# A change to a kernel

A Trainium2 kernel in Tile for eight cores. Each change is traced through the code before it is run; then its result is given, and at the end why.

## The inputs

From the reference program:

~~~python
D_MODEL = 1024
BATCH = 1
SEQ = 512
DEPTH = 2
N_META = 16
N_A = DEPTH // 2
N_B = DEPTH - N_A
N_HEADS = 8
HEAD_DIM = D_MODEL // N_HEADS
D_FF = 2816
CONV_WIDTH = 3
BLOCK = 128
PAD = (-N_META) % BLOCK
LN_EPS = 1e-5
DEEPNORM_ALPHA = (2 * DEPTH) ** 0.25
DEEPNORM_BETA = (8 * DEPTH) ** -0.25
NEG_INF = -1e30
kernel_name = "yoco_shortconv_fox_macaron_deepnorm"
_drawn_inputs = setup_float32
def setup_float32(seed: int = 0) -> dict:
    key = jax.random.key(0)
    ks = jax.random.split(key, 20)
    f32 = jnp.float32
    def nrm(k, shape, scale):
        return jax.random.normal(k, shape, f32) * scale
    d_s = D_MODEL ** -0.5
    f_s = D_FF ** -0.5
    x = nrm(ks[0], (BATCH, SEQ, D_MODEL), 1.0)
    meta = nrm(ks[1], (N_META, D_MODEL), 1.0)
    ffn1_wg = nrm(ks[2], (DEPTH, D_MODEL, D_FF), d_s)
    ffn1_wu = nrm(ks[3], (DEPTH, D_MODEL, D_FF), d_s)
    ffn1_wd = nrm(ks[4], (DEPTH, D_FF, D_MODEL), f_s * DEEPNORM_BETA)
    ffn2_wg = nrm(ks[5], (DEPTH, D_MODEL, D_FF), d_s)
    ffn2_wu = nrm(ks[6], (DEPTH, D_MODEL, D_FF), d_s)
    ffn2_wd = nrm(ks[7], (DEPTH, D_FF, D_MODEL), f_s * DEEPNORM_BETA)
    ln_gain = 1.0 + nrm(ks[8], (DEPTH, 3, D_MODEL), 0.02)
    ln_bias = nrm(ks[9], (DEPTH, 3, D_MODEL), 0.02)
    conv_w_in = nrm(ks[10], (N_A, D_MODEL, 3 * D_MODEL), d_s)
    conv_w = nrm(ks[11], (N_A, CONV_WIDTH, D_MODEL), CONV_WIDTH ** -0.5)
    conv_w_out = nrm(ks[12], (N_A, D_MODEL, D_MODEL), d_s * DEEPNORM_BETA)
    w_k = nrm(ks[13], (D_MODEL, D_MODEL), d_s)
    w_v = nrm(ks[14], (D_MODEL, D_MODEL), d_s * DEEPNORM_BETA)
    w_f = nrm(ks[15], (D_MODEL, N_HEADS), d_s * 0.5)
    kv_w = jnp.concatenate([w_k, w_v, w_f], axis=1)
    f_bias = 3.0 + nrm(ks[16], (N_HEADS,), 0.5)
    attn_w_q = nrm(ks[17], (N_B, D_MODEL, D_MODEL), d_s)
    attn_w_o = nrm(ks[18], (N_B, D_MODEL, D_MODEL), d_s * DEEPNORM_BETA)
    return {"x": x, "meta": meta,
            "ffn1_wg": ffn1_wg, "ffn1_wu": ffn1_wu, "ffn1_wd": ffn1_wd,
            "ffn2_wg": ffn2_wg, "ffn2_wu": ffn2_wu, "ffn2_wd": ffn2_wd,
            "ln_gain": ln_gain, "ln_bias": ln_bias,
            "conv_w_in": conv_w_in, "conv_w": conv_w, "conv_w_out": conv_w_out,
            "kv_w": kv_w, "f_bias": f_bias,
            "attn_w_q": attn_w_q, "attn_w_o": attn_w_o}
def setup_float32(seed=0):
    import zlib
    import numpy as np
    out = dict(_drawn_inputs(seed))
    spreads = {}
    factors = {'meta': 10.935, 'f_bias': 26.624, 'attn_w_q': 2.986}
    for name, (base, spread) in spreads.items():
        noise = np.random.default_rng([zlib.crc32(name.encode()), seed]).standard_normal(out[name].shape)
        drawn = base * np.exp(spread * noise) if base else spread * noise
        out[name] = __import__('jax').numpy.asarray(drawn.astype(out[name].dtype))
    for name, factor in factors.items():
        out[name] = (out[name] * factor).astype(out[name].dtype)
    return out
def setup_inputs():
    return {k: jnp.asarray(v).astype(jnp.bfloat16) for k, v in setup_float32(0).items()}
~~~

## The kernel

This version passes the check below.

~~~python
from concourse import mybir
import concourse.bass as bass
from concourse.masks import make_identity, make_causal_mask
CORES = ("core_a", "core_b", "hbm")
def input_shard_spec():
    return {
        "ffn1_wg": (None, None, CORES),
        "ffn1_wu": (None, None, CORES),
        "ffn1_wd": (None, CORES, None),
        "ffn2_wg": (None, None, CORES),
        "ffn2_wu": (None, None, CORES),
        "ffn2_wd": (None, CORES, None),
        "conv_w": (None, None, CORES),
        "conv_w_out": (None, CORES, None),
        "attn_w_q": (None, None, CORES),
        "attn_w_o": (None, CORES, None),
        "f_bias": (CORES,),
    }
GROUPS = [list(range(8))]
ALPHA = 4.0 ** 0.25
EPS = 1e-5
FT = ((0, 128), (128, 128), (256, 96))
SEED = -1.8343391965361263e-20
C3, CA, CB, CC = -0.31380043, 2.525840348338506, -1.675495131029699, 2.764005295886142
DG = ((0, 3), (3, 6), (6, 8))
NCH = 4
T0 = (0, 144, 272, 400)
NS = (144, 128, 128, 128)
NT0 = (18, 16, 16, 16)
KT = [(0, 16), (16, 144), (144, 272), (272, 400), (400, 528)]
BANKS = {"mm": 5, "ln": 2, "tr": 1}
LOAD_START = 15.0
LOAD_DUTY = 0.42
WARM = 0.0
NSEMS = 12
def PS(li, c):
    return (li, c) != (5, 3)
def RS(li, c):
    return False
def PR(li, c):
    return -(li * 4 + c)
class Plan:
    COLL = (0.65, 0.35)
    def __init__(self):
        self.ops = []
        self.last_w = {}
        self.readers = {}
        self.cur = 0
    def bank(self, kind):
        return {"kind": kind, "ops": [], "tile": None}
    def op(self, eng, dur, fn, r=(), w=(), b=(), prio=None, table=None, release=0.0, kind=None):
        i = len(self.ops)
        deps = set()
        for k in r:
            deps |= self.last_w.get(k, set())
            self.readers.setdefault(k, set()).add(i)
        for k in w:
            deps |= self.last_w.get(k, set()) | self.readers.get(k, set())
            self.last_w[k] = {i}
            self.readers[k] = set()
        deps.discard(i)
        for x in b:
            x["ops"].append(i)
        engs = (eng,) if isinstance(eng, str) else eng
        self.ops.append(dict(i=i, engs=engs, dur=dur, fn=fn, deps=deps, b=b, prio=self.cur if prio is None else prio, table=table, release=release, kind=kind, w=list(w)))
        return i
    @staticmethod
    def lat(a, e, b):
        if a["kind"] == "coll":
            return Plan.COLL[1]
        if a["kind"] == "rs":
            return 2.9
        if a["kind"] == "load":
            return 1.0
        if b["kind"] == "rs":
            return 0.25
        pre = Plan.COLL[0] if b["kind"] == "coll" else 0.15
        if e == "PE":
            return 0.0 if "PE" in b["engs"] else 0.2
        return pre
    def schedule(self):
        ops = self.ops
        n = len(ops)
        succ = [[] for _ in range(n)]
        for o in ops:
            for d in o["deps"]:
                succ[d].append(o["i"])
        tail = [0.0] * n
        for o in reversed(ops):
            i = o["i"]
            tail[i] = o["dur"] + max([Plan.lat(o, o["engs"][0], ops[s]) + tail[s] for s in succ[i]], default=0.0)
        pending = [len(o["deps"]) for o in ops]
        ready = [o["release"] for o in ops]
        free = {"PE": 0.0, "DVE": 0.0, "ACT": 0.0, "POOL": 0.0, "DMA": 0.0, "NET": 0.0}
        table = None
        slots = {k: [0.0] * c for k, c in BANKS.items()}
        left = {}
        cand = set(o["i"] for o in ops if not o["deps"])
        end = [0.0] * n
        start = [0.0] * n
        placed = [None] * n
        def alloc_at(o):
            t = 0.0
            for x in o["b"]:
                if "slot" not in x:
                    f = [s for s in slots[x["kind"]] if s is not None]
                    if not f:
                        return None
                    t = max(t, min(f))
            return t
        done = 0
        while done < n:
            opts = []
            for i in cand:
                o = ops[i]
                a = alloc_at(o)
                if a is None:
                    continue
                for e in o["engs"]:
                    t = max(ready[i], free[e], a)
                    opts.append((t, e, i))
            assert opts, "no operation can run"
            t0 = min(t for t, _, _ in opts)
            best = min((x for x in opts if x[0] <= t0 + 1e-9), key=lambda x: (-ops[x[2]]["prio"], -tail[x[2]], x[2]))
            t, e, i = best
            o = ops[i]
            cand.discard(i)
            dur = o["dur"]
            if e == "ACT" and o["table"] is not None and table not in o["table"]:
                table = o["table"][0]
                dur += 1.3
            for x in o["b"]:
                if "slot" not in x:
                    s = min((s for s in range(len(slots[x["kind"]])) if slots[x["kind"]][s] is not None), key=lambda s: slots[x["kind"]][s])
                    x["slot"] = s
                    slots[x["kind"]][s] = None
                    x["left"] = len(x["ops"])
                    x["end"] = 0.0
            start[i], end[i], placed[i] = t, t + dur, e
            free[e] = t + dur
            for x in o["b"]:
                x["left"] -= 1
                x["end"] = max(x["end"], t + dur + 0.2)
                if x["left"] == 0:
                    slots[x["kind"]][x["slot"]] = x["end"]
            for s in succ[i]:
                pending[s] -= 1
                ready[s] = max(ready[s], end[i] + Plan.lat(o, e, ops[s]))
                if pending[s] == 0:
                    cand.add(s)
            done += 1
        self.start, self.end, self.placed = start, end, placed
        return sorted(range(n), key=lambda i: (start[i], i))
def kernel(tc, ins, outs):
    nc = tc.nc
    bf = mybir.dt.bfloat16
    f32 = mybir.dt.float32
    i32 = mybir.dt.int32
    A = mybir.ActivationFunctionType
    Op = mybir.AluOpType
    X = mybir.AxisListType.X
    V = nc.vector
    S = nc.scalar
    G = nc.gpsimd
    out = outs[0]
    class PE:
        last = None
        def matmul(self, *a, **k):
            self.last = nc.tensor.matmul(*a, **k)
        def transpose(self, *a, **k):
            self.last = nc.tensor.transpose(*a, **k)
    T = PE()
    SYNC = mybir.DependencyInfo(mybir.DependencyClass.Sync, mybir.DependencyReason.DATA)
    RSQ = (
        (3, 2, SEED, 2, Op.mult, Op.mult, ("r",), "r2"),
        (4, 3, SEED, 1, Op.mult, Op.mult, ("r2", "v"), "w"),
        (6, 4, CB, 4, Op.add, Op.mult, ("w",), "q"),
        (7, 4, -CA, 2, Op.add, Op.mult, ("w", "r"), "f"),
        (5, 6, CC, 7, Op.add, Op.mult, ("q", "f"), "rs"),
    )
    P = Plan()
    op = P.op
    def mmt(n, cols):
        return n * max(0.027, cols * 0.000514)
    def vt_(cols, rate=0.96):
        return 0.065 + cols / rate / 1000
    with (
        tc.tile_pool(name="w", bufs=1) as wp,
        tc.tile_pool(name="act", bufs=1) as ap,
        tc.tile_pool(name="ps", bufs=1, space=bass.MemoryType.PSUM) as pp,
    ):
        made = {}
        def at(shape, dt, name):
            if name not in made:
                made[name] = ap.tile(shape, dt, name=name)
            return made[name]
        banks = {k: [pp.tile([128, 8, 128], bf, name=f"tr{i}") if k == "tr" else pp.tile([128, 512], f32, name=f"{k}{i}") for i in range(c)]
                 for k, c in BANKS.items()}
        def B(x):
            return banks[x["kind"]][x["slot"]]
        pid = nc.sync.partition_id()
        pidg = nc.gpsimd.partition_id()
        def evac(dst, src, eng):
            if eng == "ACT":
                S.copy(dst, src)
            else:
                V.tensor_copy(dst, src)
        EV = ("ACT", "DVE")
        load_clock = [0.0]
        def load(key, us, dst, src, late=True):
            rel = 1.2
            if late:
                rel = LOAD_START + load_clock[0] / LOAD_DUTY
                load_clock[0] += us
            i = op("DMA", us, lambda e: nc.sync.dma_start(out=dst(), in_=src()), w=[key], kind="load", release=rel)
            P.ops[i]["prio"] = -100 - i / 1000
            P.ops[i]["late"] = late
        xs = wp.tile([128, 4, 1024], bf, name="xs")
        xm = wp.tile([16, 1024], bf, name="xm")
        lnp_raw = wp.tile([48, 2, 128], bf, name="lnp_raw")
        cw_raw = wp.tile([128, 3], bf, name="cw_raw")
        fb_raw = wp.tile([128, 1], bf, name="fb_raw")
        W = {}
        def load_w(name, l, cols, late=True, key=None):
            t = wp.tile([128, 8, cols], bf, name=f"{name}_{l}")
            src = lambda: ins[name][l].rearrange("(k p) f -> p k f", p=128)
            n = 2 if cols > 128 else 1
            for a in range(n):
                ks = slice(a * 8 // n, (a + 1) * 8 // n)
                load((name, l, a), cols * 8 / 1310 / n, lambda ks=ks: t[:, ks], lambda ks=ks: src()[:, ks], late)
            return t, [(name, l, a) for a in range(n)]
        def load_wd(name, l, late=True):
            t = wp.tile([128, 3, 1024], bf, name=f"{name}_{l}")
            load((name, l, 0), 1.58, lambda: t[:, 0:2], lambda: ins[name][l, 0:256].rearrange("(k p) d -> p k d", p=128), late)
            load((name, l, 1), 0.6, lambda: t[0:96, 2], lambda: ins[name][l, 256:352], late)
            return t, [(name, l, 0), (name, l, 1)]
        def load_cols(name, src, offs, tot):
            t = wp.tile([128, 8, tot], bf, name=name)
            b = 0
            for i, (o, n) in enumerate(offs):
                load((name, i), 1.46 if n > 1 else 0.45, lambda b=b, n=n: t[:, :, b:b + n],
                     lambda o=o, n=n: src.rearrange("(k p) c -> p k c", p=128)[:, :, bass.ds(pid * n + o, n)])
                b += n
            return t, [(name, i) for i in range(len(offs))]
        def load_row(name):
            t = wp.tile([128, 1024], bf, name="r_" + name)
            load((name, 0), 0.8, lambda: t[:], lambda: ins[name][0])
            return t, [(name, 0)]
        def xload(c):
            load(("xs", c), 0.78, lambda: xs[:, c], lambda: ins["x"][0, c * 128:(c + 1) * 128], False)
        load(("xm",), 0.09, lambda: xm[:], lambda: ins["meta"][:, :], False)
        xload(0)
        W["g", 0, 1] = load_w("ffn1_wg", 0, 352, False)
        xload(1)
        W["u", 0, 1] = load_w("ffn1_wu", 0, 352, False)
        load(("lnp0",), 0.07, lambda: lnp_raw[:, 0], lambda: ins["ln_gain"][:, :, :].rearrange("l s (k p) -> (l s k) p", p=128), False)
        load(("lnp1",), 0.07, lambda: lnp_raw[:, 1], lambda: ins["ln_bias"][:, :, :].rearrange("l s (k p) -> (l s k) p", p=128), False)
        xload(2)
        W["d", 0, 1] = load_wd("ffn1_wd", 0, False)
        xload(3)
        load(("cw_raw",), 0.17, lambda: cw_raw[:], lambda: ins["conv_w"][0].rearrange("j c -> c j"), False)
        load(("fb_raw",), 0.06, lambda: fb_raw[:], lambda: ins["f_bias"][None, :].to_broadcast([128, 1]), False)
        wcin, wcin_k = load_cols("wcin", ins["conv_w_in"][0], ((1024, 128), (2048, 128), (0, 128)), 384)
        wcout, wcout_k = load_row("conv_w_out")
        for s in ("g", "u"):
            W[s, 0, 2] = load_w("ffn2_w" + s, 0, 352)
        W["d", 0, 2] = load_wd("ffn2_wd", 0)
        wkv, wkv_k = load_cols("wkv", ins["kv_w"], ((0, 128), (1024, 128), (2048, 1)), 257)
        for s in ("g", "u"):
            W[s, 1, 1] = load_w("ffn1_w" + s, 1, 352)
        W["d", 1, 1] = load_wd("ffn1_wd", 1)
        wq, wq_k = load_w("attn_w_q", 0, 128)
        wo, wo_k = load_row("attn_w_o")
        for s in ("g", "u"):
            W[s, 1, 2] = load_w("ffn2_w" + s, 1, 352)
        W["d", 1, 2] = load_wd("ffn2_wd", 1)
        ident = wp.tile([128, 128], bf, name="ident")
        make_identity(nc, ident[:])
        onesd = wp.tile([128, 128], bf, name="onesd")
        V.memset(onesd[:], 1.0 / 1024)
        gexp = wp.tile([128, 2, 48, 18], bf, name="gexp")
        cdiag = wp.tile([128, 3, 128], bf, name="cdiag")
        cmask = wp.tile([128, 128], bf, name="cmask")
        utri = wp.tile([128, 128], f32, name="utri")
        onesf = wp.tile([128, 128], f32, name="onesf")
        ones3 = wp.tile([3, 128], bf, name="ones3")
        fg = wp.tile([128, 6, 5], f32, name="fg")
        pre = wp.tile([128, 6], f32, name="pre")
        fc = wp.tile([128, 5, 3], bf, name="fc")
        fb = wp.tile([128, 1], f32, name="fb")
        ubuf = wp.tile([128, 2 + 528], bf, name="ubuf")
        lng = wp.tile([128, 2, 48], bf, name="lng")
        cw = wp.tile([128, 3], f32, name="cw")
        s5 = wp.tile([1, 1], bf, name="s5")
        kT = wp.tile([128, 528], bf, name="kT")
        vt = wp.tile([128, 5, 128], bf, name="vt")
        ct = wp.tile([3, 528], bf, name="ct")
        op("ACT", 0.06, lambda e: S.activation(s5[0:1, 0:1], ident[0:1, 0:1], A.Silu), w=["s5"], table=("silu",))
        wb = P.bank("mm")
        for _ in range(7):
            op("PE", 0.43, lambda e: [T.matmul(B(wb)[:, 0:128], lhsT=onesd[:], rhs=onesd[:], start=True, stop=True) for _ in range(4)], b=[wb], release=0.8)
        def setup():
            x = P.bank("tr")
            def tr(e):
                for j in range(2):
                    T.transpose(B(x)[:, j, 0:48], lnp_raw[:, j], ident[0:48, 0:48])
            op("PE", 0.15, tr, r=[("lnp0",), ("lnp1",)], w=["lngp"], b=[x])
            op("DVE", 0.2, lambda e: V.tensor_copy(lng[:], B(x)[:, 0:2, 0:48]), r=["lngp"], w=["lng"], b=[x])
            for li in range(6):
                for j in range(2):
                    op("POOL", 0.35, lambda e, j=j, li=li: G.tensor_copy(
                        gexp[:, j, li * 8:(li + 1) * 8], lng[:, j, li * 8:(li + 1) * 8].unsqueeze(2).to_broadcast([128, 8, 18])),
                        r=["lng"], w=[("gexp", j, li)])
                if li == 0:
                    op("POOL", 0.2, lambda e: G.tensor_copy(cw[:], cw_raw[:]), r=[("cw_raw",)], w=["cw"])
                    def cd(e):
                        G.memset(ubuf[:, 0:2], 0.0)
                        for j in range(3):
                            G.tensor_scalar(out=cdiag[:, j], in0=ident[:], scalar1=cw[:, j:j + 1], scalar2=None, op0=Op.mult)
                    op("POOL", 1.0, cd, r=["cw"], w=["cdiag"])
            def rest(e):
                make_causal_mask(nc, cmask[:], -1e30)
                G.memset(onesf[:], 1.0)
                G.memset(utri[:], 1.0)
                G.affine_select(out=utri[:], in_=utri[:], compare_op=Op.is_ge, fill=0.0, base=0, pattern=[[1, 128]], channel_multiplier=-1)
                G.memset(ones3[:], 1.0)
                G.memset(fg[:, 0], 1e30)
                G.memset(pre[:, 0:1], 0.0)
                G.tensor_copy(fb[:], fb_raw[:])
            op("POOL", 4.0, rest, r=[("fb_raw",)], w=["consts"])
        def transpose_in(c, dst, parts):
            for src, key, lo, n in parts:
                x = P.bank("tr")
                def tr(e, src=src, n=n, x=x):
                    for k in range(8):
                        T.transpose(B(x)[:, k, 0:n], src[:, k * 128:(k + 1) * 128], ident[0:n, 0:n])
                op("PE", 0.53 if n > 16 else 0.22, tr, r=[key], w=[("trx", c, lo)], b=[x])
                for a in (0, 4):
                    op(EV, vt_(4 * n), lambda e, a=a, lo=lo, n=n, x=x: evac(dst[:, a:a + 4, lo:lo + n], B(x)[:, a:a + 4, 0:n], e),
                       r=[("trx", c, lo)], w=[("h", c, a, lo)], b=[x])
        class Rows:
            def __init__(self, tile, flat, keys, lo=0):
                self.tile, self.flat, self.lo, self.keys = tile, flat, lo, keys
            def rhs(self, k):
                return self.tile[:, k, self.lo:] if self.flat else self.tile[:, :, k, :]
        def mm8(x, lo, n, lhs, h, rows=128):
            def f(e):
                for k in range(8):
                    T.matmul(B(x)[0:rows, lo:lo + n], lhsT=lhs(k), rhs=h.rhs(k), start=(k == 0), stop=(k == 7))
            return f
        def down(c, li, wfn, wk, rhs, rk, ks, N, nt):
            part = at([128, 64 * NT0[c]], bf, f"part{c}")[:, 0:64 * nt].rearrange("p (s k t) -> p s k t", s=8, k=8)
            for gi, (d0, d1) in enumerate(DG):
                x = P.bank("mm")
                def mm(e, d0=d0, d1=d1, x=x):
                    for d in range(d0, d1):
                        for i, (k, kn) in enumerate(ks):
                            T.matmul(B(x)[:, (d - d0) * N:(d - d0 + 1) * N], lhsT=wfn(k, kn, d), rhs=rhs[0:kn, k], start=(i == 0), stop=(i == len(ks) - 1))
                op("PE", mmt((d1 - d0) * len(ks), N), mm, r=wk + rk, w=[("dn", c, gi)], b=[x])
                op(EV, vt_((d1 - d0) * N), lambda e, d0=d0, d1=d1, x=x: evac(
                    part[:, :, d0:d1].rearrange("p s d t -> p d s t"),
                    B(x)[:, 0:(d1 - d0) * N].rearrange("p (d s t) -> p d s t", s=8, t=nt), e),
                    r=[("dn", c, gi)], w=[("part", c, gi)], b=[x])
            return part
        def ffn(c, li, l, s, h, N, nt):
            P.cur = PR(li, c)
            (wg, wgk), (wu, wuk), (wd, wdk) = W["g", l, s], W["u", l, s], W["d", l, s]
            act = at([128, 3, N], bf, f"act{c}_{N}")
            sg = at([128, 3, N], bf, f"sg{c}_{N}")
            th = at([128, 3, N], f32, f"th{c % 2}") if l == 1 else None
            for w, wk, nm in ((wg, wgk, "g"), (wu, wuk, "u")):
                x = P.bank("mm")
                for i, (f0, fn) in enumerate(FT):
                    op("PE", mmt(8, N), mm8(x, i * N, N, lambda k, w=w, f0=f0, fn=fn: w[:, k, f0:f0 + fn], h, fn),
                       r=wk + h.keys, w=[("p" + nm, c, i)], b=[x])
                for pi, (p, a, b) in enumerate(((128, 0, 2), (96, 2, 3))):
                    cols = (b - a) * N
                    pk = [("p" + nm, c, i) for i in range(a, b)]
                    src = lambda x=x, p=p, a=a, b=b: B(x)[0:p, a * N:b * N]
                    fl = lambda t, p=p, a=a, b=b: t[0:p, a:b].rearrange("p a n -> p (a n)")
                    if nm == "u":
                        op("DVE", vt_(cols), lambda e, src=src, fl=fl: V.scalar_tensor_tensor(
                            out=fl(act), in0=fl(sg), scalar=0.5 if l == 0 else 0.25, in1=src(), op0=Op.mult, op1=Op.mult),
                            r=pk + [("sg", c, pi)], w=[("act", c, pi)], b=[x])
                    elif l == 0:
                        op("ACT", 0.06 + cols / 1200, lambda e, src=src, fl=fl: S.activation(fl(sg), src(), A.Silu),
                           r=pk, w=[("sg", c, pi)], b=[x], table=("silu",))
                    else:
                        op("ACT", 0.06 + cols / 1200, lambda e, src=src, fl=fl: S.activation(fl(th), src(), A.Tanh, scale=0.5),
                           r=pk, w=[("th", c % 2, pi)], b=[x], table=("silu", "exp"))
                        op("DVE", vt_(cols), lambda e, src=src, fl=fl: V.scalar_tensor_tensor(
                            out=fl(sg), in0=fl(th), scalar=1.0, in1=src(), op0=Op.add, op1=Op.mult),
                            r=pk + [("th", c % 2, pi)], w=[("sg", c, pi)], b=[x])
            return down(c, li, lambda k, kn, d: wd[0:kn, k, d * 128:(d + 1) * 128], wdk, act, [("act", c, 0), ("act", c, 1)],
                        [(i, fn) for i, (_, fn) in enumerate(FT)], N, nt)
        def exchange(c, nt, dst, src, r, w, tile, part=None, **pat):
            sem = sems[2 * c + ("repeat" in pat)]
            rs = "reduce" in pat
            def go(e):
                inc = cc.remote_dma_broadcast_einops(dst(), src(), remote_sem=sem, **pat)
                cc.wait_inc(sem, inc, acquire=[tile[:]], acquire_for_writing=[part] if rs else [])
            if not rs:
                op("DMA", 0.82 if nt == 18 else 0.73, go, r=r, w=w, kind="coll")
                return
            told = sems[8 + c]
            word = FLAGS[c]
            def tell(e):
                inc = cc.remote_dma_broadcast_einops(word[:, :, :], part[:, 0, 0, 0:1], remote_sem=told, repeat="R p f -> S p R f")
                cc.wait_inc(told, inc, acquire=[word[:], part])
            op("DMA", 0.05, tell, r=r, w=[("word", c)], kind="coll")
            op("NET", 0.05, go, r=r + [("word", c)], w=w + r, kind="rs")
        def reduce_ln(c, li, part, nt, hres, hk, final=False):
            n = 8 * nt
            yy = at([128, 8, 2, nt], bf, f"yy{c}_{nt}")
            y = yy[:, :, 0]
            x = P.bank("ln")
            pk = [("part", c, g) for g in range(3)]
            if RS(li, c):
                recv = RSUM[c]
                exchange(c, nt, lambda: recv[:, 0:n], lambda: part.rearrange("p s k t -> p (s k t)"), pk, [("rsum", c)], recv, part,
                         reduce="R p (S f) -> S p f", op=Op.add)
                op("DVE", vt_(n), lambda e: V.scalar_tensor_tensor(
                    out=y, in0=hres, scalar=ALPHA, in1=recv[:, 0:n].rearrange("p (k t) -> p k t", k=8), op0=Op.mult, op1=Op.add),
                   r=[("rsum", c), hk], w=[("y", c)])
            else:
                recv = RECV[c]
                exchange(c, nt, lambda: recv[:, :, 0:n], lambda: part.rearrange("p s k t -> p s (k t)"), pk, [("recv", c)], recv,
                         rearrange="R p S f -> S p R f")
                m = 8
                if PS(li, c):
                    m = 4
                    op("DVE", vt_(4 * n, 1.92), lambda e: V.tensor_tensor(out=recv[:, 0:4, 0:n], in0=recv[:, 0:4, 0:n], in1=recv[:, 4:8, 0:n], op=Op.add),
                       r=[("recv", c)], w=[("recv", c)])
                def sm8(e):
                    for r in range(m):
                        T.matmul(B(x)[:, 0:n], lhsT=ident[:], rhs=recv[:, r, 0:n], start=(r == 0), stop=(r == m - 1))
                op("PE", mmt(m, n), sm8, r=[("recv", c)], w=[("sum", c)], b=[x])
                op("DVE", vt_(n), lambda e: V.scalar_tensor_tensor(
                    out=y, in0=hres, scalar=ALPHA, in1=B(x)[:, 0:n].rearrange("p (k t) -> p k t", k=8), op0=Op.mult, op1=Op.add),
                   r=[("sum", c), hk], w=[("y", c)], b=[x])
            def sq(e):
                if e == "ACT":
                    S.activation(yy[:, :, 1], y, A.Square)
                else:
                    V.tensor_tensor(out=yy[:, :, 1], in0=y, in1=y, op=Op.mult)
            op(("DVE", "ACT"), vt_(n, 1.9), sq, r=[("y", c)], w=[("y2", c)])
            st = lambda a, b: B(x)[:, 160 + a * nt:160 + b * nt]
            def stats(e):
                for k in range(8):
                    T.matmul(st(0, 2), lhsT=onesd[:], rhs=yy[:, k].rearrange("p a t -> p (a t)"), start=(k == 0), stop=(k == 7))
            op("PE", mmt(8, 2 * nt), stats, r=[("y", c), ("y2", c)], w=[("st", c)], b=[x])
            sm = at([128, 8, nt], f32, f"sm{c}_{nt}")
            bc = lambda a: a.unsqueeze(1).to_broadcast([128, 8, nt])
            z = at([128, 2, 8, nt], bf, f"z{c}_{nt}")
            gk = lambda j: gexp[:, j, li * 8:(li + 1) * 8, 0:nt]
            K = lambda *a: [("lnk", c) + (i,) for i in a]
            op("ACT", 0.07, lambda e: S.activation(sm[:, 0], st(0, 1), A.Square), r=[("st", c)], w=K("m2"), b=[x])
            op("DVE", 0.09, lambda e: V.scalar_tensor_tensor(out=sm[:, 1], in0=st(1, 2), scalar=EPS, in1=sm[:, 0], op0=Op.add, op1=Op.subtract),
               r=[("st", c)] + K("m2"), w=K("v"), b=[x])
            op("DVE", vt_(n), lambda e: V.tensor_tensor(out=z[:, 0], in0=y, in1=bc(st(0, 1)), op=Op.subtract), r=[("st", c), ("y", c)], w=K("z0"), b=[x])
            op("DVE", 0.085, lambda e: V.tensor_scalar(out=sm[:, 2].bitcast(i32), in0=sm[:, 1].bitcast(i32), scalar1=1, scalar2=-1,
                                                      op0=Op.logical_shift_right, op1=Op.bitwise_xor), r=K("v"), w=K("r"))
            op("DVE", vt_(n, 1.9), lambda e: V.tensor_tensor(out=z[:, 1], in0=z[:, 0], in1=gk(0), op=Op.mult), r=K("z0") + [("gexp", 0, li)], w=K("z1"))
            for o_, a, sc, b, p0, p1, rr, ww in RSQ:
                op("DVE", 0.09, lambda e, o_=o_, a=a, sc=sc, b=b, p0=p0, p1=p1: V.scalar_tensor_tensor(
                    out=sm[:, o_], in0=sm[:, a], scalar=sc, in1=sm[:, b], op0=p0, op1=p1), r=K(*rr), w=K(ww))
            zr = at([128, 8, nt], bf, f"zr{c}_{nt}")
            op("DVE", vt_(n), lambda e: V.scalar_tensor_tensor(out=zr[:], in0=bc(sm[:, 5]), scalar=SEED * C3, in1=z[:, 1], op0=Op.mult, op1=Op.mult),
               r=K("rs", "z1"), w=K("zr"))
            if not final:
                hs = at([128, 8, nt], bf, f"hs{c}_{li % 2}_{nt}")
                op("DVE", vt_(n, 1.9), lambda e: V.tensor_tensor(out=hs[:], in0=zr[:], in1=gk(1), op=Op.add),
                   r=K("zr") + [("gexp", 1, li)], w=[("hs", c, li % 2)])
                return hs
            o = at([128, nt, 4, 2], bf, f"of{c}")
            op("DVE", vt_(n), lambda e: V.tensor_tensor(out=o[:].rearrange("p t k j -> p (k j) t"), in0=zr[:], in1=gk(1), op=Op.add),
               r=K("zr") + [("gexp", 1, li)], w=[("o", c)])
            return o
        def gather(c, li, hs, nt, flat=False):
            if flat:
                hT = HFLAT[c]
                dst, pat = hT[:].rearrange("p k (r t) -> p k r t", r=8), "R p k t -> S p k R t"
                key = ("hF", c)
            else:
                hT = HT[c, li % 2]
                dst, pat = hT[:, :, :, 0:nt], "R p k t -> S p R k t"
                key = ("hT", c, li % 2)
            exchange(c, nt, lambda: dst, lambda: hs[:], [("hs", c, li % 2)], [key], hT, repeat=pat)
            return Rows(hT if flat or nt == NT0[c] else hT[:, :, :, 0:nt], flat, [key])
        def conv(c, li, h, N, nt):
            P.cur = PR(li, c)
            t0 = T0[c]
            sb = at([128, 2, N], bf, f"cv{c}")
            xs_ = [P.bank("mm") for _ in range(3)]
            for j in range(3):
                op("PE", mmt(8, N), mm8(xs_[j], 0, N, lambda k, j=j: wcin[:, k, j * 128:(j + 1) * 128], h), r=[wcin_k[j]] + h.keys, w=[("cp", c, j)], b=[xs_[j]])
                if j == 1:
                    op("DVE", vt_(N), lambda e: V.tensor_tensor(out=ubuf[:, 2 + t0:2 + t0 + N], in0=sb[:, 0], in1=B(xs_[1])[:, 0:N], op=Op.mult),
                       r=[("cs", c, 0), ("cp", c, 1)], w=[("ub", c)], b=[xs_[1]])
                else:
                    op(EV, vt_(N), lambda e, j=j: evac(sb[:, j // 2], B(xs_[j])[:, 0:N], e), r=[("cp", c, j)], w=[("cs", c, j // 2)], b=[xs_[j]])
            x = P.bank("mm")
            def taps(e):
                for j in range(3):
                    T.matmul(B(x)[:, 0:N], lhsT=cdiag[:, j], rhs=ubuf[:, t0 + j:t0 + j + N], start=(j == 0), stop=(j == 2))
            op("PE", mmt(3, N), taps, r=["cdiag", ("ub", c)] + ([("ub", c - 1)] if c else []), w=[("cy", c)], b=[x])
            zc = at([128, 1, N], bf, f"zc{c}")
            op("DVE", vt_(N), lambda e: V.tensor_tensor(out=zc[:, 0], in0=sb[:, 1], in1=B(x)[:, 0:N], op=Op.mult), r=[("cs", c, 1), ("cy", c)], w=[("zc", c)], b=[x])
            return down(c, li, lambda k, kn, d: wcout[:, d * 128:(d + 1) * 128], wcout_k, zc, [("zc", c)], [(0, 128)], N, nt)
        def kv(c, h, N):
            P.cur = PR(2.6, c)
            x = P.bank("mm")
            op("PE", mmt(8, N), mm8(x, 0, N, lambda k: wkv[:, k, 0:128], h), r=[wkv_k[0]] + h.keys, w=[("pk", c)], b=[x])
            op(EV, vt_(N), lambda e: evac(kT[:, T0[c]:T0[c] + N], B(x)[:, 0:N], e), r=[("pk", c)], w=[("kT", c)], b=[x])
            tiles = [(0, 0, 16), (1, 16, 144)] if c == 0 else [(c + 1, 0, 128)]
            for j, a, b in tiles:
                y = P.bank("mm")
                def mm(e, a=a, b=b, y=y):
                    for k in range(8):
                        T.matmul(B(y)[0:b - a, 0:129], lhsT=h.tile[:, k, a:b], rhs=wkv[:, k, 128:257], start=(k == 0), stop=(k == 7))
                op("PE", mmt(8, 129), mm, r=wkv_k[1:] + h.keys, w=[("pv", j)], b=[y])
                op("DVE", 0.07, lambda e, a=a, b=b, j=j, y=y: V.tensor_scalar(
                    out=fg[0:b - a, 0, j:j + 1], in0=B(y)[0:b - a, 128:129], scalar1=fb[0:b - a, 0:1], scalar2=None, op0=Op.add),
                   r=[("pv", j), "consts"], w=[("fcol", j)], b=[y])
                op(EV, vt_(128), lambda e, a=a, b=b, j=j, y=y: evac(vt[0:b - a, j], B(y)[0:b - a, 0:128], e), r=[("pv", j)], w=[("vt", j)], b=[y])
        def forget(j0, j1):
            n = j1 - j0
            t = fg[:, :, j0:j1]
            x, y = P.bank("mm"), P.bank("tr")
            F = lambda *a: [("f", i, j0) for i in a]
            op("DVE", 0.08, lambda e: V.scalar_tensor_tensor(out=t[:, 1], in0=t[:, 0], scalar=-1.0, in1=t[:, 0], op0=Op.mult, op1=Op.max),
               r=[("fcol", j) for j in range(j0, j1)], w=F(1))
            op("ACT", 0.1, lambda e: S.activation(t[:, 2], t[:, 1], A.Exp, scale=-1.0), r=F(1), w=F(2), table=("exp",))
            def y0(e):
                V.tensor_scalar(out=t[:, 3], in0=t[:, 2], scalar1=-0.306852819, scalar2=1.0, op0=Op.mult, op1=Op.add)
                V.tensor_tensor(out=t[:, 3], in0=t[:, 3], in1=t[:, 2], op=Op.mult)
            op("DVE", 0.3, y0, r=F(2), w=F(3))
            op("ACT", 0.1, lambda e: S.activation(t[:, 1], t[:, 3], A.Exp), r=F(3), w=F(1, 8), table=("exp",))
            def halley(e):
                V.scalar_tensor_tensor(out=t[:, 4], in0=t[:, 2], scalar=1.0, in1=t[:, 1], op0=Op.add, op1=Op.subtract)
                V.scalar_tensor_tensor(out=t[:, 5], in0=t[:, 2], scalar=1.0, in1=t[:, 1], op0=Op.add, op1=Op.add)
                V.reciprocal(t[:, 5], t[:, 5])
                V.scalar_tensor_tensor(out=t[:, 3], in0=t[:, 0], scalar=0.0, in1=t[:, 3], op0=Op.min, op1=Op.subtract)
                V.scalar_tensor_tensor(out=t[:, 4], in0=t[:, 4], scalar=-2.0, in1=t[:, 5], op0=Op.mult, op1=Op.mult)
                V.tensor_tensor(out=t[:, 4], in0=t[:, 4], in1=t[:, 3], op=Op.add)
            op("DVE", 1.1, halley, r=F(2, 3, 8), w=F(4))
            op("DVE", 0.08, lambda e: V.tensor_tensor_scan(out=pre[:, j0 + 1:j1 + 1], data0=onesf[:, 0:n], data1=t[:, 4], initial=pre[:, j0:j0 + 1], op0=Op.mult, op1=Op.add),
               r=F(4) + ["consts", ("pre", j0)], w=[("pre", j1)])
            def cum(e):
                T.matmul(B(x)[:, j0:j1], lhsT=utri[:], rhs=t[:, 4], start=True, stop=False)
                T.matmul(B(x)[:, j0:j1], lhsT=onesf[:], rhs=pre[:, j0:j1], start=False, stop=True)
            op("PE", 0.5, cum, r=["consts", ("pre", j1)] + F(4), w=F(5), b=[x])
            def chain(e):
                ps = B(x)[:, j0:j1]
                V.tensor_scalar(out=fc[:, j0:j1, 0], in0=ps, scalar1=-1.0, scalar2=None, op0=Op.mult)
                V.scalar_tensor_tensor(out=t[:, 5], in0=ps, scalar=-1.0, in1=fc[:, j0:j1, 0], op0=Op.mult, op1=Op.subtract)
                V.tensor_copy(fc[:, j0:j1, 1], t[:, 5])
                V.tensor_tensor(out=fc[:, j0:j1, 2], in0=t[:, 5], in1=fc[:, j0:j1, 1], op=Op.subtract)
            op("DVE", 0.8, chain, r=F(5), w=F(6), b=[x])
            def tr(e):
                for j in range(j0, j1):
                    T.transpose(B(y)[0:3, j - j0], fc[:, j], ident[:])
            op("PE", 0.07 * n, tr, r=F(6), w=F(7), b=[y])
            def out_(e):
                a = j0
                if j0 == 0:
                    V.tensor_copy(ct[:, 0:16], B(y)[0:3, 0, 0:16])
                    a = 1
                V.tensor_copy(ct[:, KT[a][0]:KT[j1 - 1][1]].rearrange("p (j t) -> p j t", t=128), B(y)[0:3, a - j0:n])
            op("DVE", vt_(128 * n) + (0.08 if j0 == 0 else 0), out_, r=F(7), w=[("ct", j) for j in range(j0, j1)], b=[y])
        def attn(c, li, h, nt):
            P.cur = PR(li, c)
            N = 128
            x = P.bank("mm")
            op("PE", mmt(8, N), mm8(x, 0, N, lambda k: wq[:, k], h), r=wq_k + h.keys, w=[("pq", c)], b=[x])
            qT = at([128, N], bf, f"qT{c}")
            op("ACT", 0.17, lambda e: S.mul(qT[:], B(x)[:, 0:N], 128.0 ** -0.5), r=[("pq", c)], w=[("qT", c)], b=[x])
            nj = c + 2
            nk = KT[nj - 1][1]
            groups = [list(range(nj))] if c < 3 else [[0, 1, 2], [3, 4]]
            sm = at([128, 8], f32, f"am{c}")
            p = at([128, 528], bf, f"p{c}")
            scs = []
            for gi, js in enumerate(groups):
                sc = P.bank("mm")
                lo, hi = KT[js[0]][0], KT[js[-1]][1]
                def score(e, sc=sc, lo=lo, hi=hi, js=js):
                    T.matmul(B(sc)[:, 0:hi - lo], lhsT=qT[:], rhs=kT[:, lo:hi], start=True, stop=False, skip_group_check=True)
                    T.matmul(B(sc)[:, 0:hi - lo], lhsT=ones3[:], rhs=ct[:, lo:hi], start=False, stop=js[-1] != nj - 1, skip_group_check=True)
                    if js[-1] == nj - 1:
                        T.matmul(B(sc)[:, hi - lo - 128:hi - lo], lhsT=ident[:], rhs=cmask[:], start=False, stop=True, skip_group_check=True)
                op("PE", mmt(1, 2 * (hi - lo)) + 0.27, score, r=[("qT", c), "consts"] + [("ct", j) for j in js] + [("kT", max(0, j - 1)) for j in js], w=[("sc", c, gi)], b=[sc])
                op("DVE", vt_(hi - lo), lambda e, sc=sc, lo=lo, hi=hi, gi=gi: V.tensor_reduce(
                    out=sm[:, gi:gi + 1], in_=B(sc)[:, 0:hi - lo], axis=X, op=Op.max, negate=True), r=[("sc", c, gi)], w=[("mx", c, gi)], b=[sc])
                scs.append((sc, lo, hi))
            two = len(groups) == 2
            mk = [("mx", c, 0)]
            if two:
                op("DVE", 0.07, lambda e: V.tensor_tensor(out=sm[:, 2:3], in0=sm[:, 0:1], in1=sm[:, 1:2], op=Op.min), r=[("mx", c, 0), ("mx", c, 1)], w=[("mx", c, 2)])
                mk = [("mx", c, 2)]
            nmax = sm[:, 2:3] if two else sm[:, 0:1]
            for gi, (sc, lo, hi) in enumerate(scs):
                op("ACT", 0.1 + (hi - lo) / 1200, lambda e, sc=sc, lo=lo, hi=hi, gi=gi: S.activation(
                    p[:, lo:hi], B(sc)[:, 0:hi - lo], A.Exp, bias=nmax, accum_out=sm[:, 3 + gi:4 + gi]), r=mk + [("sc", c, gi)], w=[("p", c, gi)], b=[sc], table=("exp",))
            pk = [("p", c, gi) for gi in range(len(groups))]
            def norm(e):
                if two:
                    V.tensor_tensor(out=sm[:, 5:6], in0=sm[:, 3:4], in1=sm[:, 4:5], op=Op.add)
                V.reciprocal(sm[:, 6:7], sm[:, 5:6] if two else sm[:, 3:4])
                V.tensor_scalar(out=p[:, 0:nk], in0=p[:, 0:nk], scalar1=sm[:, 6:7], scalar2=None, op0=Op.mult)
            op("DVE", 0.75 if two else 0.5, norm, r=pk, w=[("pn", c)])
            t = P.bank("tr")
            pT = at([128, 5, 128], bf, f"pT{c}")
            def tr(e):
                for j in range(nj):
                    a, b = KT[j]
                    T.transpose(B(t)[0:b - a, j], p[:, a:b], ident[:])
            op("PE", mmt(nj, 128) + 0.2, tr, r=[("pn", c)], w=[("pt", c)], b=[t])
            op("ACT", 0.17, lambda e: S.copy(pT[0:16, 0], B(t)[0:16, 0]), r=[("pt", c)], w=[("pT", c, 0)], b=[t])
            op("DVE", vt_(128 * (nj - 1)), lambda e: V.tensor_copy(pT[:, 1:nj], B(t)[:, 1:nj]), r=[("pt", c)], w=[("pT", c, 1)], b=[t])
            po = P.bank("mm")
            def pv(e):
                for j in range(nj):
                    kn = KT[j][1] - KT[j][0]
                    T.matmul(B(po)[:, 0:128], lhsT=vt[0:kn, j], rhs=pT[0:kn, j], start=(j == 0), stop=(j == nj - 1))
            op("PE", mmt(nj, 128) + 0.2, pv, r=[("pT", c, 0), ("pT", c, 1)] + [("vt", j) for j in range(nj)], w=[("po", c)], b=[po])
            oT = at([128, 1, N], bf, f"oT{c}")
            op(EV, vt_(128), lambda e: evac(oT[:, 0], B(po)[:, 0:128], e), r=[("po", c)], w=[("oT", c)], b=[po])
            return down(c, li, lambda k, kn, d: wo[:, d * 128:(d + 1) * 128], wo_k, oT, [("oT", c)], [(0, 128)], N, nt)
        def emit(c, o):
            t = P.bank("tr")
            def tr(e):
                for j in range(2):
                    T.transpose(B(t)[0:64, j], o[:, :, :, j].rearrange("p t k -> p (t k)"), ident[:])
            op("PE", 0.13, tr, r=[("o", c)], w=[("ot", c)], b=[t])
            osb = at([64, 2, 128], bf, f"osb{c}")
            op(EV, vt_(256), lambda e: evac(osb[:], B(t)[0:64, 0:2], e), r=[("ot", c)], w=[("osb", c)], b=[t])
            od = OD[c]
            odv = od[0:64].rearrange("p k n -> p (k n)")[:, 0:2048].rearrange("p (r f) -> p r f", r=8)
            exchange(c, 16, lambda: odv, lambda: osb[:].rearrange("p j f -> p (j f)"), [("osb", c)], [("od", c)], od, repeat="R p f -> S p R f")
            outs_.append(lambda e: nc.sync.dma_start(
                out=out[0, c * 128:(c + 1) * 128].rearrange("(r t) (k f) -> (t k) r f", r=8, k=4), in_=odv))
        CS = range(NCH)
        RECV = [wp.tile([128, 8, 8 * NT0[c]], bf, name=f"recv{c}") for c in CS]
        HT = {(c, j): wp.tile([128, 8, 8, NT0[c]], bf, name=f"hT{c}_{j}") for c in CS for j in range(2)}
        HFLAT = [wp.tile([128, 8, NS[c]], bf, name=f"hF{c}") for c in CS]
        OD = [W["g", 0, 1][0], W["u", 0, 1][0], W["g", 0, 2][0], W["u", 0, 2][0]]
        RSUM = [wp.tile([128, 8 * NT0[c]], bf, name=f"rsum{c}") for c in CS]
        outs_ = []
        h = [None] * NCH
        hs = [None] * NCH
        FLAGS = [wp.tile([128, 8, 1], bf, name=f"word{c}") for c in CS]
        shared = [t[:] for t in OD + RECV + RSUM + FLAGS + list(HT.values()) + HFLAT]
        parts_ = [at([128, 64 * NT0[c]], bf, f"part{c}")[:] for c in CS]
        with tc.collective(replica_groups=GROUPS, shared_outs=shared, shared_ins=parts_, sems=NSEMS) as cc:
            sems = list(cc.sems)
            setup()
            for c in CS:
                P.cur = PR(0, c)
                t = HFLAT[c]
                lo = NS[c] - 128
                parts = [(xs[:, c], ("xs", c), lo, 128)]
                if c == 0:
                    parts.insert(0, (xm[:], ("xm",), 0, 16))
                transpose_in(c, t, parts)
                keys = [("h", c, a, p[2]) for p in parts for a in (0, 4)]
                h[c] = Rows(t, True, keys)
                nt = NT0[c]
                r0 = at([128, 8, nt], bf, f"hs{c}_1_{nt}")
                op("POOL", 0.4, lambda e, t=t, r0=r0, nt=nt: G.tensor_copy(r0[:], t[:, :, bass.ds(pidg * nt, nt)]), r=keys, w=[("hs", c, 1)])
                part = ffn(c, 0, 0, 1, h[c], NS[c], nt)
                hs[c] = reduce_ln(c, 0, part, nt, r0[:], ("hs", c, 1))
                h[c] = gather(c, 0, hs[c], nt)
            for c in CS:
                part = conv(c, 1, h[c], NS[c], NT0[c])
                hs[c] = reduce_ln(c, 1, part, NT0[c], hs[c][:], ("hs", c, 0))
                h[c] = gather(c, 1, hs[c], NT0[c])
            for c in CS:
                part = ffn(c, 2, 0, 2, h[c], NS[c], NT0[c])
                hs[c] = reduce_ln(c, 2, part, NT0[c], hs[c][:], ("hs", c, 1))
                h[c] = gather(c, 2, hs[c], NT0[c], flat=True)
            for c in CS:
                kv(c, h[c], NS[c])
                if c == 0:
                    r0 = at([128, 8, 16], bf, "hs0_2_16")
                    op("POOL", 0.4, lambda e, r0=r0: G.tensor_copy(r0[:], HFLAT[0][:, :, bass.ds(pidg * 16 + 16, 16)]), r=[("hF", 0)], w=[("hs", 0, 2)])
                    hres, hk = r0, ("hs", 0, 2)
                else:
                    hres, hk = hs[c], ("hs", c, 0)
                if c == 1:
                    forget(0, 3)
                elif c == 3:
                    forget(3, 5)
                hx = Rows(h[c].tile, True, h[c].keys, 16 if c == 0 else 0)
                part = ffn(c, 3, 1, 1, hx, 128, 16)
                hs[c] = reduce_ln(c, 3, part, 16, hres[:], hk)
                h[c] = gather(c, 3, hs[c], 16)
            for c in CS:
                part = attn(c, 4, h[c], 16)
                hs[c] = reduce_ln(c, 4, part, 16, hs[c][:], ("hs", c, 1))
                h[c] = gather(c, 4, hs[c], 16)
            for c in CS:
                part = ffn(c, 5, 1, 2, h[c], 128, 16)
                o = reduce_ln(c, 5, part, 16, hs[c][:], ("hs", c, 0), final=True)
                emit(c, o)
            for c, f in enumerate(outs_):
                i = op("DMA", 0.8, f, r=[("od", c)] + ([("sum", 3)] if c < 3 else []), kind="out")
                P.ops[i]["late"] = c < 3
            order = P.schedule()
            posts = sorted((max(0.0, P.start[i] - 1.4) if P.ops[i].get("late") and P.ops[i]["kind"] == "load" else P.start[i], i) for i in order)
            pe = [i for i in order if P.placed[i] == "PE"]
            fill = {}
            for a, b in zip(pe, pe[1:]):
                gap = P.start[b] - P.end[a]
                if gap > 0.2 and P.ops[a]["prio"] > PR(5, 3) - 0.5 and P.start[a] > 8:
                    fill[a] = min(int((gap - 0.1) * WARM / 0.066), 40)
            ET = mybir.EngineType
            with tc.manual_schedule(engines={ET.PE, ET.DVE, ET.Activation, ET.SP}):
                for _, i in posts:
                    o = P.ops[i]
                    r = o["fn"](P.placed[i])
                    for _ in range(fill.get(i, 0)):
                        T.matmul(banks["ln"][0][:, 256:384], lhsT=ident[:], rhs=ident[:], start=True, stop=True, skip_group_check=True)
                    if o.get("late") and T.last is not None:
                        tc.add_manual_dep(r.ins, T.last.ins.name, SYNC, reason="weights stay out of the way of exchanges")
~~~

## The check

Each version is built for the chip and then run in the instruction-level simulator with its race detector on. The run must end, and the outputs must be finite and agree with the reference within bounds. A version can fail by a data race, a semaphore race, a deadlock, NaN or inf, wrong values, a read of memory that it has not written, or a refusal by the build. The simulator fills memory that was never written with NaN and refuses most reads of bytes that still belong to an earlier tile. Tile gives a tile its slot at its first write; tiles of one tag take their slots in the order in which the code first writes them, while other ready work may be reordered; a deadlock over slots is found when the kernel is built. The race detector takes semaphore waits and drains, with what follows from them, as order. Queue order serves between TensorE's matmuls and transposes, except in the row-tile case below; on another engine it does not order a compute instruction's write after an earlier compute instruction's read, whatever the distance. It also counts as data races, when nothing orders them, two engines on one PSUM bank and 32-partition quadrant, reads included; two matmuls from different row tiles of one tiling mode into one bank and quadrant; and two Pool instructions in which different Q7 cores both read or both write the same 16 partitions, the cores being counted from each operand's start partition. A wait on an engine's compute instruction covers its earlier compute instructions. Most reads of SBUF or PSUM bytes last written under another tensor's name are refused, padding included.

## Change 1, to the kernel above

~~~diff
--- before.py
+++ after.py
@@ -32,11 +32,11 @@
 LOAD_START = 15.0
 LOAD_DUTY = 0.42
 WARM = 0.0
-NSEMS = 12
+NSEMS = 38
 def PS(li, c):
-    return (li, c) != (5, 3)
+    return False
 def RS(li, c):
-    return False
+    return li in (0, 2, 3, 5) and (li, c) != (5, 3)
 def PR(li, c):
     return -(li * 4 + c)
 class Plan:
@@ -402,7 +402,8 @@
             if not rs:
                 op("DMA", 0.82 if nt == 18 else 0.73, go, r=r, w=w, kind="coll")
                 return
-            told = sems[8 + c]
+            told = sems.pop()
+            sem = sems.pop()
             word = FLAGS[c]
             def tell(e):
                 inc = cc.remote_dma_broadcast_einops(word[:, :, :], part[:, 0, 0, 0:1], remote_sem=told, repeat="R p f -> S p R f")
~~~

### Trace

1. The hunks in order.
   - `NSEMS` goes from 12 to 38 and feeds `sems=NSEMS`.
   - `PS` becomes always False, so the DVE pre-add over `recv[:, 0:4]` disappears.
   - `RS` becomes true for li 0, 2, 3, 5 except (5,3). `reduce_ln` now uses `RSUM[c]`, `FLAGS[c]` and a reducing transfer.
   - `exchange` takes `told` and `sem` from `sems.pop()` instead of `sems[8 + c]` and the shared `sems[2*c]`.

2. Semaphore count. The reducing calls number 4·4 − 1 = 15, and each pops two, so 30 go. The list has 38 and ends with 8. The first pair is indices 37 and 36, and the last pair is 9 and 8. Plain exchanges index `sems[2 * c + ("repeat" in pat)]`, at most 7, which is never popped. The early lookup is evaluated before the pops and stays in range. Pops occur in `exchange`, not in the closures. The total is below the 256 per core.

3. Semaphore reuse. Each `told` and reducing `sem` serves one round. `sems[2*c]` serves li 1 and 4 (and li 5 for c=3). Between those uses stand gathers from every core, whose `hs` needs the previous result. The gathers on `sems[2*c+1]` alternate with a reduction that needs all cores. No two rounds on one semaphore are open at once.

4. `PS` False. With m = 8, `sm8` issues eight identity matmuls over `recv[:, r, 0:n]`, start at r=0 and stop at r=7. All eight slices come from the exchange. This sums in fp32 and closes on `start=(r == 0), stop=(r == m - 1)`.

5. The `ln` bank on the reducing path. `sm8` is absent and y reads `recv` from SBUF. `stats` starts at column 160 with `start=(k == 0)` and writes 2·nt columns, 160 to 195 for nt=18. Nobody reads columns 0:144. No unwritten PSUM is read.

6. Shapes. For c=0, li=0, `part` is [128, 8·8·18] = [128, 1152]; `(S f)` gives f=144, and `recv[:, 0:n]` has n=144. At li=3 nt=16 gives 1024 and 128. `RSUM` and `FLAGS` already exist and are in `shared`, so SBUF does not grow. `word` is [128,8,1] and receives one column from each of eight cores.

7. Key bookkeeping. The out operations need `("sum", 3)`. Since (5,3) stays off the reducing path, `w=[("sum", c)]` still precedes them at li=5. Closed.

8. Meaning of the handshake. `tell` sends a word, then `wait_inc(told, inc, acquire=[word[:], part])`. `go` passes `part` as source and lists `acquire_for_writing=[part]`; `shared_ins=parts_` exposes it. These lines fit a transfer in which a core reads its peers' `part`. The peer's word must therefore mean that the peer's whole `part` is written.

9. Does the word mean that? Its source is `part[:, 0, 0, 0:1]`: slice s=0, k=0, t=0, bytes 0 and 1 of each partition. `down` fills `part` by three evacuations from `DG`: k 0..2, k 3..5 and k 6..7. Only the first overlaps the source. For nt=16 the second starts at element 48 and the third at 96.

10. Could `r=pk` close it? `pk` has all three keys, but `Plan.op` uses them only to compute `deps`, start times and trace order. No instruction dependency is added from `deps`; `add_manual_dep` is reached only for operations marked late. Real waits come from accessed bytes, so the word waits for group 0 alone by the printed lines.

11. Does queue order close it? Evacuations run on `EV = ("ACT", "DVE")`, the word on a DMA path. A wait on group 0's instruction covers earlier work on that engine, not groups 1 and 2 traced later. The local `go` waits for the local `part`, but says nothing of a peer's. Peer B can receive A's word and read A's elements from 48 on while A's evacuation is unfinished. Whether a remote send also releases everything in `shared_ins` is builder code that is left out; that would be the only closing mechanism.

12. Reuse of `part` and `word`. Part is rewritten at the next layer after a gather from all cores, each following its own reduction; `acquire_for_writing=[part]` adds the local wait. The next word follows the same gather. `RSUM` is read by DVE before y and so before the next round. These close.

13. Values. The reduction yields a bf16 sum in place of fp32 PSUM accumulation. The old path already rounded pair sums to bf16 through the DVE add, so a gross error is not indicated; intermediate precision is not printed.

14. Forecast. Semaphore counts, shapes and banks close. The open fault is the first reducing round, (0,0): a peer's read of k 3..7 in `part` is ordered only after the evacuation of k 0..2. A data race is expected first. The reservation is an unseen release over shared inputs, which would let the version pass.

Verdict before the run: it fails with a data race (chance of passing: 40 in 100).

### Result

The version failed with a data race.

~~~text
concourse.bass_interp.WorkerRaceCondition: Worker process crashed during simulation: 1 (exit code 1), 2 (exit code 1), 3 (exit code 1), 4 (exit code 1), 5 (exit code 1), 6 (exit code 1), 7 (exit code 1), 8 (exit code 1)
Worker 1 raised bass_rust.RaceCondition: Multi-core race on part0_185: prior op issued by core 0, current op issued by core 2 (detected on core 0)
READ(part0_185) without proper synchronization with prior op WRITE(part0_185) which is core 0 Activation instruction #10, but this READ is only synchronized with core 0 Activation instructions through #9.
Prior Instruction I-466 : ACT TensorCopy wait:S[PE_88]>=144 out=[dt.bfloat16@part0_185_set+54:[[1152, 128], [18, 3], [144, 8], [1, 18]]] in=[dt.float32@mm0_103_set:[[512, 128], [1, 432]]]  update:S[Activation_88]++1 layer=timed_kernel
Current Instruction I-515 :  PL RemoteDMABroadcastHostgenTriggerAnt wait:S[DMAHOSTGEN1_88]>=16 out=[dt.bfloat16@rsum0_177_set:[[144, 128], [1, 144]]] in=[dt.bfloat16@part0_185_set:[[1152, 128], [1, 1152]]] contiguous_bytes=288 remote_sem=137 remote_sem_name=collective_36_88 local_sem_update=SyncUpdate(sync_type='semaphore', id=153, ant_name='DMAHOSTGEN2_88', update_mode='sem-add-imm', update_value=16, update_reg=None) src_stride_d=288 src_stride_i=262144 src_stride_j=0 dst_stride_s=0 dst_stride_i=262144 dst_stride_j=0 dim_i=128 dim_j=1 dst_shared=False cce=1 cce_dtype=6 replica_group_size=8 po [cut]
Prior Instruction Traceback:
File "kernel.py", line 722, in kernel
r = o["fn"](P.placed[i])
File "kernel.py", line 360, in <lambda>
op(EV, vt_((d1 - d0) * N), lambda e, d0=d0, d1=d1, x=x: evac(
File "kernel.py", line 205, in evac
S.copy(dst, src)
~~~

## Trying a fix

Step 9 found it. ACT instruction #10, I-466, writes `part0` from element 54 = 3·18, the second `DG` group; I-515, cut in print, is covered only through #9. The word's source must overlap all three evacuations, in every reducing round.

~~~diff
--- before.py
+++ after.py
@@ -407,5 +407,6 @@
             word = FLAGS[c]
             def tell(e):
-                inc = cc.remote_dma_broadcast_einops(word[:, :, :], part[:, 0, 0, 0:1], remote_sem=told, repeat="R p f -> S p R f")
+                flat = part.rearrange("p s k t -> p (s k t)")
+                inc = cc.remote_dma_broadcast_einops(word[:, :, 0:2 * nt + 4], flat[:, 6 * nt - 2:8 * nt + 2], remote_sem=told, repeat="R p f -> S p R f")
                 cc.wait_inc(told, inc, acquire=[word[:], part])
             op("DMA", 0.05, tell, r=r, w=[("word", c)], kind="coll")
@@ -651,5 +652,5 @@
         h = [None] * NCH
         hs = [None] * NCH
-        FLAGS = [wp.tile([128, 8, 1], bf, name=f"word{c}") for c in CS]
+        FLAGS = [wp.tile([128, 8, 40], bf, name=f"word{c}") for c in CS]
         shared = [t[:] for t in OD + RECV + RSUM + FLAGS + list(HT.values()) + HFLAT]
         parts_ = [at([128, 64 * NT0[c]], bf, f"part{c}")[:] for c in CS]
~~~

Elements 6·nt−2 to 8·nt+1 hold the end of k=5, all of k=6 and k=7, and the next slice's k=0, so the word waits for all three evacuations. At nt=18 it has 40 columns, at nt=16 36. Each word tile grows to 640 bytes per partition, a small addition. Semaphore counts stay. The remaining risks are a reuse race in a later round, hidden so far, and the bf16 reduction's precision; a pass is likelier than not. Chance of passing: 77 in 100.

The patched version passed the check.

The run confirms that a word whose source overlaps all three evacuations orders the pull. It was not run on a chip. The patch cures the fault and keeps the reducing path and its semaphores. It gives up a one-column word and the send before the later groups are written. "the next slice's k=0" is too wide: the range holds its first two elements, enough to overlap group 0. That the source "must overlap all three evacuations" is stricter than needed: a group whose evacuation is ordered before an overlapped one needs no overlap of its own. All reducing rounds share `tell`, so no other place needs mending.

## Why change 1 failed

The deciding rule, from the code and the message, is that a ready word vouches only for the writes that its source bytes overlap, and for what else is ordered before the word is sent. Before the change `RS` returned False, so these lines did not run: the push had all of `part` as its source and waited for every group.

On a chip the same order is missing: core 2 may pull k 3 to 7 before core 0 has written them and sum stale data. Whether the timing ever allows it is not run.

The trace in hindsight. Steps 9 to 11 decided it, and they hold. Step 11's "from 48 on" takes the nt = 16 figure of step 9; in the reported round nt is 18, and the second group starts at 54.

Step 11 left open whether a send releases everything in `shared_ins`, a point resting on builder code left out. The result settles that it did not order this pull. The reading of `reduce=` as a pull in step 8 was inferred from the arguments and is confirmed. The pass of the patched version, with `RS` and `NSEMS` as change 1 set them, also supports the closings on semaphores, shapes and values in the simulator. Step 7 is loose in one point: only the out operations of c = 0 to 2 name `("sum", 3)`, by `if c < 3`.

To carry over. For a pull behind a ready word, check that every write of the pulled buffer either overlaps the bytes the word is sent from or is ordered before the word is sent; planner keys do not order a peer's read.
